# A change to a kernel

A Trainium2 kernel in raw Bass. Each change is traced through the code before it is run; then its result is given, and at the end why.

## The inputs

From the reference program:

~~~python
D_MODEL = 1024
BATCH = 1
SEQ = 256
DEPTH = 1
CHUNK = 64
LEFT_CHUNKS = 8
BAND = LEFT_CHUNKS + 1
ATTN_HEADS = 8
HEAD_DIM = 64
ATTN_WIDTH = ATTN_HEADS * HEAD_DIM
REL_MAX = 256
REL_SIZE = (CHUNK - 1) + REL_MAX + 1
SSM_WIDTH = D_MODEL // 2
SSM_GROUP = 16
SSM_GROUPS = SSM_WIDTH // SSM_GROUP
SSM_STATE = 64
DT_MIN = 0.001
DT_MAX = 0.1
N_BRANCHES = 2
IN_WIDTH = 3 * ATTN_WIDTH + SSM_WIDTH + N_BRANCHES * D_MODEL
N_EXPERTS = 32
TOP_K = 4
D_EXPERT = D_MODEL
SWIGLU_LIMIT = 7.0
SWIGLU_ALPHA = 1.702
EXPERT_BLOCK = 256
LN_EPS = 1e-5
DEEPNORM_ALPHA = (2 * DEPTH) ** 0.25
DEEPNORM_BETA = (8 * DEPTH) ** -0.25
NEG_INF = -1e30
kernel_name = "streaming_hybrid_relattn_s5_moe"
~~~

The reference program's inputs, by name, type and shape:

~~~text
x: float32 [1, 256, 1024]
ln_in_g: float32 [1024]
ln_in_b: float32 [1024]
w_in: float32 [1, 1024, 4096]
b_gate: float32 [1, 2048]
rel_bias: float32 [1, 8, 320]
lam_re: float32 [1, 32, 64]
lam_im: float32 [1, 32, 64]
log_dt: float32 [1, 32]
ssm_b_re: float32 [1, 32, 64, 16]
ssm_b_im: float32 [1, 32, 64, 16]
ssm_c_re: float32 [1, 32, 16, 64]
ssm_c_im: float32 [1, 32, 16, 64]
ssm_d: float32 [1, 512]
w_glu: float32 [1, 512, 1024]
w_up_attn: float32 [1, 512, 1024]
w_up_ssm: float32 [1, 512, 1024]
w_o: float32 [1, 1024, 1024]
ln1_g: float32 [1, 1024]
ln1_b: float32 [1, 1024]
router_w: float32 [1, 1024, 32]
router_b: float32 [1, 32]
w_gate_up: float32 [1, 32, 1024, 2048]
b_gate_up: float32 [1, 32, 2048]
w_down: float32 [1, 32, 1024, 1024]
b_down: float32 [1, 32, 1024]
ln2_g: float32 [1, 1024]
ln2_b: float32 [1, 1024]
~~~

## The kernel

This version passes the check below. Parts that the changes do not touch are left out, as marked.

~~~python
from contextlib import ExitStack
import numpy as np
import concourse.bass as bass
from concourse import mybir
F32 = mybir.dt.float32
I32 = mybir.dt.int32
U32 = mybir.dt.uint32
ALU = mybir.AluOpType
ACT = mybir.ActivationFunctionType
AX_X = mybir.AxisListType.X
P = 128
T = 256
TT = T // P
D = 1024
KD = D // P
AW = 512
KA = AW // P
HEADS, HD = 8, 64
# ... lines 19 to 23 left out
E = 32
TOPK = 4
CAP = 64
ROUNDS = T // CAP
PAIRS = E // 2
# ... lines 29 to 31 left out
ALPHA = 2.0 ** 0.25
MAGIC = 12582912.0
TWO_PI = 6.2831845
INV_2PI = float(1.0 / (2.0 * np.pi))
GELU_A, GELU_C = 0.044715, 0.7978845608028654
FAR = 1000.0
# ... lines 38 to 44 stand in the diff
        def sb(name, shape, dt=F32):
            return ctx.enter_context(nc.sbuf_tensor(name, shape, dt))
        def sem(name):
            return ctx.enter_context(nc.semaphore(name))
        gu_ring = sb("gu_ring", [P, 2, KD, 2 * D])
        dn_ring = sb("dn_ring", [P, KD, D])
        stream = [gu_ring[:, 0, 2 * s:2 * s + 2, :].rearrange("p a n -> p (a n)") for s in range(4)]
# ... lines 52 to 55 left out
        gatesT = g1[:, 12288:16384].rearrange("p (n t) -> p n t", n=16)
# ... lines 57 to 72 left out
        hT = hT_mem[:, :].rearrange("p (k t) -> p k t", k=KD)
        mixT = hT
        XT = hT_mem[:, 0:1024].rearrange("p (k c) -> p k c", k=KD)
        wide = sb("wide", [P, 2048])
        s_re = wide[:, 0:1024].rearrange("p (i t) -> p i t", i=4)
# ... lines 78 to 86 stand in the diff
        z_im = mid[:, 1024:2048].rearrange("p (i t) -> p i t", i=4)
        tmp = mid[:, 2048:3072].rearrange("p (i t) -> p i t", i=4)
        S1 = mid[:, 0:2048].rearrange("p (h k) -> p h k", h=HEADS)
        S0 = mid[:, 2048:3072].rearrange("p (h k) -> p h k", h=HEADS)
        rows = mid[:, 0:2048].rearrange("p (r d) -> p r d", r=2)
        actT = mid[:, 0:512].rearrange("p (k c) -> p k c", k=4)
        ysb = mid[:, 512:1024]
# ... lines 94 to 96 left out
        bdn = mid[:, 2048:3072]
        ln2_rows = [hT_mem[:, 1024:2048], mid[:, 2048:3072]]
        attnT_m = sb("attnT", [P, 1024])
        attnT = attnT_m[:, :].rearrange("p (j t) -> p j t", j=KA)
        GTz = attnT_m[:, :].rearrange("p (a f t) -> p a f t", a=2, f=2)
        consts = sb("consts", [P, O_END])
        ident = consts[:, O_ID:O_ID + 128]
        upper = consts[:, O_UP:O_UP + 128]
# ... lines 105 to 110 stand in the diff
        decay = sb("decay", [P, ST])
        turn = sb("turn", [P, ST])
        stat = sb("stat", [P, TT, 2, 6])
        mv = sb("mv", [P, TT, 2])
        rstd = sb("rstd", [P, TT])
        half_power = sb("half_power", [P, 1])
        negmax = sb("negmax", [P, 2, HEADS])
        psums = sb("psums", [P, 2, HEADS])
        logits = sb("logits", [P, TT, E])
        top = sb("top", [P, TT, 8])
        topi = sb("topi", [P, TT, 8], U32)
# ... lines 122 to 135 stand in the diff
        x_in = [sem(f"x_in{i}") for i in range(TT)]
        const_in, cols_in, bc_in, relb_in, rb_in = (sem(n) for n in ("const_in", "cols_in", "bc_in", "relb_in", "rb_in"))
        rw_in, lnin_in, ln1_in, bgu_in, bdn_in, ln2_in = (sem(n) for n in ("rw_in", "lnin_in", "ln1_in", "bgu_in", "bdn_in", "ln2_in"))
        w_loaded = [sem(f"w_loaded{s}") for s in range(4)]
        gu_loaded = [[sem(f"gu_loaded{a}_{k}") for k in range(KD)] for a in range(2)]
        dn_loaded = [sem(f"dn_loaded{j}") for j in range(4)]
        vec_chain, act_chain, pool_chain = sem("vec_chain"), sem("act_chain"), sem("pool_chain")
        xhat_ready, hT_psum, hT_act, hT_vec = sem("xhat_ready"), sem("hT_psum"), sem("hT_act"), sem("hT_vec")
        dt_ready, lam_ready, decay_ready, turn_ready, sin_ready, coef_ready = (
            sem(n) for n in ("dt_ready", "lam_ready", "decay_ready", "turn_ready", "sin_ready", "coef_ready"))
        ang_ready, table_ready = sem("ang_ready"), sem("table_ready")
        qz_zero, bt_ready, ct_ready, h_ready = sem("qz_zero"), sem("bt_ready"), sem("ct_ready"), sem("h_ready")
        proj_done, proj_act, proj_vec = sem("proj_done"), sem("proj_act"), sem("proj_vec")
        bu_psum, bu_used, s_ready, y_psum, y_used = (sem(n) for n in ("bu_psum", "bu_used", "s_ready", "y_psum", "y_used"))
        gelu_arg, gelu_sig, gelu_ready = sem("gelu_arg"), sem("gelu_sig"), sem("gelu_ready")
        score_psum, score_used, max_ready, exp_done, p_norm = (sem(n) for n in ("score_psum", "score_used", "max_ready", "exp_done", "p_norm"))
        pt_psum, pt_act, pt_vec, pv_psum, attn_ready = (sem(n) for n in ("pt_psum", "pt_act", "pt_vec", "pv_psum", "attn_ready"))
        mix_ready, wo_done, h1_ready, h1T_psum, h1T_act, h1T_vec = (sem(n) for n in ("mix_ready", "wo_done", "h1_ready", "h1T_psum", "h1T_act", "h1T_vec"))
# ... lines 154 to 159 stand in the diff
        p_ready, gather_psum, xt_ready = sem("p_ready"), sem("gather_psum"), sem("xt_ready")
        sel_ready, gu_done, gu_used, dn_used = sem("sel_ready"), sem("gu_done"), sem("gu_used"), sem("dn_used")
# ... lines 162 to 168 stand in the diff
        def w_in_block(c0):
            return w_in[:, c0:c0 + 512].rearrange("(k p) n -> p k n", p=P)
        blocks = [w_in_block(c) for c in (1536, 0, 512, 1024, 2048, 2560, 3072, 3584)]
        blocks += [w.rearrange("(k p) n -> p k n", p=P) for w in (w_glu, w_us, w_ua)]
        blocks += [w_o[:, c:c + 512].rearrange("(k p) n -> p k n", p=P) for c in (0, 512)]
        def bank_of(g):
            return ps[g % 2][:, 0:T]
# ... lines 176 to 186 left out
        def _(sp):
            def load_block(i):
                if i >= 4:
                    sp.wait_ge(proj_done, after_block[i - 4])
# ... lines 191 to 193 left out
                for a in range(2):
                    ks = slice(a * nk // 2, (a + 1) * nk // 2)
                    sp.dma_start(dst[:, ks, :], src[:, ks, :]).then_inc(w_loaded[i % 4], 16)
            for tt in range(TT):
                sp.dma_start(h[:, tt, :], x[tt * P:(tt + 1) * P, :]).then_inc(x_in[tt], 16)
            load_block(0)
            sp.dma_start(bc_raw, bc_d).then_inc(bc_in, 16)
            for i in range(1, 4):
                load_block(i)
            for a in range(2):
                sp.dma_start(relb[CHUNK * a:CHUNK * a + CHUNK, :, :],
                             bass.AP(tensor=rel_bias.tensor, offset=0, ap=[[1, CHUNK], [REL, HEADS], [1, 256]])).then_inc(relb_in, 16)
            for i in range(4, len(blocks)):
                load_block(i)
            def load_gu(e, a, k):
                sp.dma_start(gu_ring[:, a, k, :], gu_src(e, k)).then_inc(gu_loaded[a][k], 16)
            def load_dn(e, j):
                sp.dma_start(dn_ring[:, 2 * j:2 * j + 2, :], dn_src(e, j)).then_inc(dn_loaded[j], 16)
            sp.wait_ge(pv_psum, 2)
            sp.wait_ge(proj_done, G_US)
# ... lines 214 to 217 left out
            sp.wait_ge(proj_done, G_UA)
            load_gu(0, 0, 2)
            load_gu(0, 0, 3)
            sp.wait_ge(proj_done, G_END)
            load_gu(0, 0, 4)
            load_gu(0, 0, 5)
            sp.wait_ge(mix_ready, KD)
            load_gu(1, 1, 6)
            load_gu(1, 1, 7)
            sp.wait_ge(wo_done, 3)
            load_gu(0, 0, 6)
            load_gu(0, 0, 7)
            sp.wait_ge(wo_done, 4)
            load_gu(0, 0, 1)
            load_gu(0, 0, 0)
            def gu_loads(n, e, a):
                for i, k in enumerate(K_ORDER):
                    if i % 2 == 0:
                        sp.wait_ge(gu_used, n * KD + (i + 2 - 2 * KD))
                    sp.dma_start(gu_ring[:, a, k, :],
                                 w_gu[bass.ds(e, 1), k * P:(k + 1) * P, :].rearrange("o p n -> (o p) n")).then_inc(gu_loaded[a][k], 16)
            def dn_loads(n, e):
                for i, j in enumerate(J_ORDER):
                    if i % 2 == 0:
# ... lines 242 to 257 stand in the diff
                with sp.Fori(1, ROUNDS) as rnd:
                    with sp.Fori(0, PAIRS) as pair:
                        for a in range(2):
                            n, e = rnd * E + pair * 2 + a, pair * 2 + a
                            gu_loads(n, e, a)
# ... lines 263 to 265 left out
            for tt in range(TT):
                sp.wait_ge(out_ready, tt + 1)
                sp.dma_start(out[tt * P:(tt + 1) * P, :], h[:, tt, :]).then_inc(out_done, 16)
            sp.wait_ge(out_done, 16 * TT)
        @block.scalar
        def _(act):
            chain = [0]
            def link(ins):
                chain[0] += 1
                ins.then_inc(act_chain, 1)
                act.wait_ge(act_chain, chain[0])
            act.dma_start(cols[:, :], cols_d).then_inc(cols_in, 16)
            act.dma_start(consts[:, :], consts_d).then_inc(const_in, 16)
            act.dma_start(rwb[:, :], router_b.to_broadcast([P, E])).then_inc(rb_in, 16)
            act.wait_ge(cols_in, 16)
            act.activation(lamw[:, 0, :], cols[:, C_DT:C_DT + ST], ACT.Exp).then_inc(dt_ready, 1)
            act.wait_ge(lam_ready, 1)
            act.activation(decay[:, :], lamw[:, 1, :], ACT.Exp).then_inc(decay_ready, 1)
# ... lines 284 to 286 left out
            def tables(b):
# ... lines 288 to 291 left out
                act.activation(cosT[:, b], cosT[:, b], ACT.Copy, scale=-2.0, bias=1.0).then_inc(table_ready, 1)
            for k in (0, 1, 4, 5):
                act.wait_ge(hT_psum, k // 2 + 1)
                act.activation(hT[:, k, :], ps[4 + k // 2][:, (k % 2) * T:(k % 2) * T + T], ACT.Identity,
                               bias=cols[:, C_B + k:C_B + k + 1], scale=cols[:, C_G + k:C_G + k + 1]).then_inc(hT_act, 1)
            tables(0)
            def evac(g):
                act.wait_ge(proj_done, g + 1)
# ... lines 300 to 319 left out
                ins.then_inc(proj_act, 1)
# ... lines 321 to 329 left out
            for g in range(G_GATE + 4, G_GATE + 12):
                evac(g)
            act.wait_ge(gelu_arg, 1)
            act.activation(gel, gel, ACT.Sigmoid, scale=2.0 * GELU_C).then_inc(gelu_sig, 1)
# ... lines 334 to 349 stand in the diff
                act.activation(dst.rearrange("p h t -> p (h t)"), ps[2 + i][:, :], ACT.Copy).then_inc(pt_act, 1)
            for tt in range(TT):
                act.wait_ge(h1T_psum, 2 * tt + 2)
                act.activation(h1T[:, 4:8, tt * P:(tt + 1) * P], ps[2 * tt + 1][:, :].rearrange("p (k t) -> p k t", k=4), ACT.Copy).then_inc(h1T_act, 1)
            for a in range(TT):
                act.wait_ge(top_ready, a + 1)
# ... lines 356 to 363 stand in the diff
                for a in range(2):
                    n = it * 2 + a
                    act.wait_ge(xg_ready, n + 1)
                    act.activation(sig, xg, ACT.Sigmoid, scale=SWALPHA).then_inc(sig_ready, 1)
                    if a == 1:
                        act.wait_ge(gather_psum, it * 2 + 3)
                        act.activation(XT[:, 0:4, :].rearrange("p k c -> p (k c)"), psM[:, :], ACT.Copy).then_inc(xt_ready, 1)
                    act.wait_ge(gt_psum, n + 2)
                    act.activation(GTz[0:64, a, 0, :], psY[0:64, 0:256], ACT.Copy).then_inc(gt_ready, 1)
                    act.activation(GTz[64:128, a, 1, :], psY[64:128, 0:256], ACT.Copy).then_inc(gt_ready, 1)
                    act.wait_ge(at_psum, n + 1)
                    act.activation(actT[:, :, :].rearrange("p k c -> p (k c)"), psY[:, :], ACT.Copy).then_inc(at_ready, 1)
                    if a == 1:
                        act.wait_ge(gather_psum, it * 2 + 4)
                        act.activation(XT[:, 4:8, :].rearrange("p k c -> p (k c)"), psA[:, :], ACT.Copy).then_inc(xt_ready, 1)
            with act.Fori(0, PAIRS) as it:
                pair_work(it)
            act.wait_ge(count_ready, 1)
# ... lines 382 to 389 left out
        def _(pool):
            chain = [0]
            def link(ins):
                chain[0] += 1
                ins.then_inc(pool_chain, 1)
                pool.wait_ge(pool_chain, chain[0])
            norms = [0]
            def inverse_deviation(tt):
                norms[0] += 1
                pool.wait_ge(var_ready, norms[0])
                pool.tensor_tensor(rstd[:, tt:tt + 1], mv[:, tt, 1:2], half_power[:, :], ALU.pow).then_inc(rstd_ready, 1)
# ... lines 401 to 420 left out
            for hf in range(2):
                q, c = slice(64 * hf, 64 * hf + 64), slice(GS * hf, GS * hf + GS)
                link(pool.tensor_copy(CT[q, 0, :, c], ctw[q, 0]))
                ins = pool.tensor_scalar(CT[q, 1, :, c], ctw[q, 2], -1.0, None, ALU.mult)
                if hf == 0:
                    link(ins)
            ins.then_inc(ct_ready, 1)
# ... lines 428 to 434 stand in the diff
            pool.wait_ge(h_ready, 1)
            for r in range(2):
                pool.dma_start(rows[:, r, :], lnrows_d[2 + r:3 + r, :].to_broadcast([P, D])).then_inc(ln1_in, 16)
            pool.wait_ge(proj_done, G_END)
            pool.dma_start(rw, router_w.rearrange("(k p) e -> p k e", p=P)).then_inc(rw_in, 16)
# ... lines 440 to 445 stand in the diff
            for r in range(2):
                pool.dma_start(ln2_rows[r], lnrows_d[4 + r:5 + r, :].to_broadcast([P, D])).then_inc(ln2_in, 16)
            def pair_work(it, pair):
                for a in range(2):
                    n, e = it * 2 + a, pair * 2 + a
                    pool.wait_ge(gu_done, n + 1)
                    picked = ident.rearrange("p (q e) -> p q e", q=4)[:, :, bass.ds(e, 1)].to_broadcast([P, 4, CAP])
                    pool.tensor_tensor(sel4[a], picked, ones[:, 0:CAP].unsqueeze(1).to_broadcast([P, 4, CAP]), ALU.mult).then_inc(sel_ready, 1)
            with pool.Fori(0, PAIRS) as it:
                pair_work(it, it)
            pool.wait_ge(count_ready, 1)
# ... lines 457 to 466 left out
        def _(dve):
            chain = [0]
            def link(ins):
                chain[0] += 1
# ... lines 471 to 481 stand in the diff
                dve.tensor_scalar(mv[:, tt, 1:2], mv[:, tt, 1:2], EPS, None, ALU.add).then_inc(var_ready, 1)
                if gain is None:
# ... lines 484 to 490 stand in the diff
                dve.wait_ge(x_in[tt], 16)
                norm_rows(tt, xhat_ready)
            L = lambda i: lamw[:, i, :]
            lre, lim = cols[:, C_RE:C_RE + ST], cols[:, C_IM:C_IM + ST]
# ... lines 495 to 500 left out
            dve.tensor_tensor(turn[:, :], L(3), L(4), ALU.subtract).then_inc(turn_ready, 1)
            dve.wait_ge(turn_ready, 1)
            for k in (2, 3, 6, 7):
                dve.wait_ge(hT_psum, k // 2 + 1)
                dve.tensor_scalar(hT[:, k, :], ps[4 + k // 2][:, (k % 2) * T:(k % 2) * T + T], cols[:, C_G + k:C_G + k + 1],
                                  cols[:, C_B + k:C_B + k + 1], ALU.mult, ALU.add).then_inc(hT_vec, 1)
            def phases(b):
# ... lines 508 to 513 left out
                dve.tensor_tensor(ang, ang, tmp, ALU.subtract).then_inc(ang_ready, 1)
# ... lines 515 to 536 left out
            def ssm_block(b):
# ... lines 538 to 572 left out
                dve.tensor_tensor(s_im, s_im, tmp, ALU.add).then_inc(s_ready, 1)
                dve.wait_ge(s_ready, b + 1)
            def y_block(b):
                dve.wait_ge(y_psum, b + 1)
                dve.scalar_tensor_tensor(out=uT[:, b, :], in0=uT[:, b, :], scalar=cols[:, C_D + b:C_D + b + 1],
                                         in1=ps[6 + b // 2][:, (b % 2) * 256:(b % 2) * 256 + 256], op0=ALU.mult, op1=ALU.add).then_inc(y_used, 1)
# ... lines 579 to 591 left out
            dve.tensor_tensor(gel, gel, uT, ALU.mult).then_inc(gelu_arg, 1)
# ... lines 593 to 595 left out
            for a, Sx in ((1, S1), (0, S0)):
                for c in range(2):
# ... lines 598 to 600 left out
                    for half in range(2 * (a + 1)):
# ... lines 602 to 606 left out
                        dve.tensor_tensor(Sx[q, hh, 0:nk], src, relb[q, hh, rev], ALU.add).then_inc(score_used, 1)
            dve.wait_ge(score_used, 12)
            for a, Sx in ((0, S0), (1, S1)):
                link(dve.tensor_reduce(negmax[:, a, :], Sx, AX_X, ALU.max))
# ... lines 611 to 636 stand in the diff
                    dve.wait_ge(mix_ready, n - 1)
                dve.tensor_tensor(gel[:, n % 2, :], bank_of(G_UA + n), gatesT[:, n, :], ALU.mult).then_inc(proj_vec, 1)
                dve.wait_ge(proj_vec, 4 + 8 + n + 1)
# ... lines 640 to 690 stand in the diff
                        where = posx[:, tt, bass.ds(it_next * 2 + a, 1)]
                        dve.tensor_scalar(Pm[:, tt, CAP * a:CAP * a + CAP], slots[:, 0:CAP], where, None, ALU.is_equal).then_inc(p_ready, 1)
            for tt in range(TT):
                for a in range(2):
# ... lines 695 to 700 stand in the diff
            def pair_work(it):
                for a in range(2):
                    n = it * 2 + a
                    dve.wait_ge(gt_psum, n + 1)
# ... lines 705 to 707 left out
                    if a == 0:
                        dve.wait_ge(gather_psum, it * 2 + 2)
                        next_rows(it + 1)
                    dve.wait_ge(gu_done, n + 3)
                    dve.tensor_scalar(xg, psA[:, :], LIMIT, None, ALU.min).then_inc(xg_ready, 1)
                    dve.tensor_scalar(xl, psB[:, :], LIMIT, -LIMIT, ALU.min, ALU.max).then_inc(ab_free, 1)
                    dve.wait_ge(xg_ready, n + 1)
                    dve.wait_ge(ab_free, n + 2)
                    dve.scalar_tensor_tensor(out=xl, in0=xl, scalar=1.0, in1=xg, op0=ALU.add, op1=ALU.mult).then_inc(lin_ready, 1)
# ... lines 717 to 720 left out
                    dve.tensor_copy(ysb, psY[:, :]).then_inc(y_ready, 1)
            with dve.Fori(0, PAIRS) as it:
                pair_work(it)
            fullest = dve.value_load(cint[0:1, 0:1], min_val=0, max_val=T)
            with dve.If(fullest > CAP):
# ... lines 726 to 743 stand in the diff
            for tt in range(TT):
                pe.wait_ge(xhat_ready, tt + 1)
                for k in range(KD):
                    c = (k % 2) * 256 + tt * P
                    ins = pe.transpose(ps[4 + k // 2][:, c:c + P], h[:, tt, k * P:(k + 1) * P], ident)
                    if tt == TT - 1 and k % 2:
                        ins.then_inc(hT_psum, 1)
            pe.wait_ge(hT_act, KD // 2)
            pe.wait_ge(hT_vec, KD // 2)
            def project(g, blk, nk, lhs, rhs):
                if g in (0, G_Q, G_K, G_V, G_GATE, G_GATE + 4, G_GATE + 8, G_GATE + 12, G_GLU, G_US, G_UA):
                    pe.wait_ge(w_loaded[blk % 4], 32 * (blk // 4 + 1))
                if g >= 2:
                    pe.wait_ge(*group_read(g - 2))
                for k in range(nk):
                    ins = pe.matmul(bank_of(g), lhs(k), rhs(k), start=(k == 0), stop=(k == nk - 1))
                ins.then_inc(proj_done, 1)
# ... lines 761 to 768 left out
            def inputs_of_states(b):
                if b == 0:
                    pe.wait_ge(bt_ready, 2)
                    pe.wait_ge(proj_act, 4)
# ... lines 773 to 811 left out
            for half in range(2):
                for hd in range(4 * half, 4 * half + 4):
                    ins = pe.matmul(ps[6 + half][:, (hd % 4) * P:(hd % 4) * P + P], QZ[:, hd, 0:P], KT[:, hd // 2, 0:P], start=True, stop=True)
                ins.then_inc(score_psum, 1)
            from_h(G_GATE + 12, 7)
            wg = stream[8 % 4].rearrange("p (k n) -> p k n", k=KA)
            pe.wait_ge(gelu_ready, 1)
# ... lines 819 to 824 stand in the diff
                    c = (hd % 2) * 256
                    pe.transpose(ps[2 + i][:, c:c + P], S0[:, hd, :], ident)
                    ins = pe.transpose(ps[2 + i][:, c + P:c + 2 * P], S1[:, hd, 0:P], ident)
                ins.then_inc(pt_psum, 1)
            for i in range(2):
# ... lines 830 to 839 stand in the diff
                for hd in (2 * j, 2 * j + 1):
                    q = slice(64 * (hd % 2), 64 * (hd % 2) + 64)
                    o = ps[2 + j // 2][q, (j % 2) * 256:(j % 2) * 256 + 256]
                    pe.matmul(o, V[:, 0, hd * HD:(hd + 1) * HD], PT0[:, hd, :], start=True, stop=False, skip_group_check=True)
# ... lines 844 to 860 stand in the diff
                    ins = pe.transpose(ps[2 * tt + k // 4][:, (k % 4) * P:(k % 4) * P + P], h[:, tt, k * P:(k + 1) * P], ident)
                    if k % 4 == 3:
                        ins.then_inc(h1T_psum, 1)
            def route(tt):
                pe.wait_ge(h1T_act, tt + 1)
                pe.wait_ge(h1T_vec, tt + 1)
                for k in range(KD):
                    ins = pe.matmul(ps[4 + tt][:, 0:E], h1T[:, k, tt * P:(tt + 1) * P], rw[:, k, :], start=(k == 0), stop=(k == KD - 1))
                ins.then_inc(logit_psum, 1)
            pe.wait_ge(mix_ready, KD)
            out_projection(0, 0)
# ... lines 872 to 882 stand in the diff
            pe.matmul(ps[6][:, E:2 * E], ones[:, :], mask[:, 0, :], start=True, stop=False)
            pe.matmul(ps[6][:, E:2 * E], upper, mask[:, 1, :], start=False, stop=True)
            pe.matmul(ps[6][:, 2 * E:3 * E], ones[:, :], mask[:, 0, :], start=True, stop=False)
            pe.matmul(ps[6][:, 2 * E:3 * E], ones[:, :], mask[:, 1, :], start=False, stop=True).then_inc(pos_psum, 1)
            def gather(i, bank):
                for k in range(4 * i, 4 * i + 4):
                    for tt in range(TT):
# ... lines 890 to 908 stand in the diff
            pe.wait_ge(gtz_zero, 1)
# ... lines 910 to 918 stand in the diff
                    if a == 0:
                        pe.wait_ge(xt_ready, it * 2 + 2)
                    pe.wait_ge(ab_free, n + 1)
                    for i, k in enumerate(K_ORDER):
                        pe.wait_ge(gu_loaded[a][k], it * 16 + 16)
                        for q in range(4):
                            bank, hf = (psA, psB)[q // 2], q % 2
# ... lines 926 to 929 left out
                    for q in range(4):
                        bank, hf = (psA, psB)[q // 2], q % 2
# ... lines 932 to 939 left out
                    if a == 0:
                        pe.wait_ge(p_ready, it * 4 + 8)
                        pe.wait_ge(xt_ready, it * 2 + 2)
# ... lines 943 to 960 left out
            with pe.Fori(0, PAIRS) as it:
                pair_work(it)
            fullest = pe.value_load(cint[0:1, 0:1], min_val=0, max_val=T)
            with pe.If(fullest > CAP):
                with pe.Fori(1, ROUNDS) as rnd:
                    with pe.Fori(0, PAIRS) as pair:
# ... lines 967 to 976 stand in the diff
    c[np.arange(P), O_MASK + np.arange(P) // GS] = 1
    return c
def kernel(**inputs):
# ... lines 980 to 1000 left out
    ins, aps = {}, []
# ... lines 1002 to 1009 left out
~~~

## The check

Each version is built for the chip and then run in the instruction-level simulator with its race detector on. The run must end, and the outputs must be finite and agree with the reference within bounds. A version can fail by a data race, a semaphore race, a deadlock, NaN or inf, wrong values, a read of memory that it has not written, or a refusal by the build. The simulator fills memory that was never written with NaN and refuses most reads of bytes that still belong to an earlier tile. The race detector takes semaphore waits and drains, with what follows from them, as order. Queue order serves between TensorE's matmuls and transposes, except in the row-tile case below; on another engine it does not order a compute instruction's write after an earlier compute instruction's read, whatever the distance. It also counts as data races, when nothing orders them, two engines on one PSUM bank and 32-partition quadrant, reads included; two matmuls from different row tiles of one tiling mode into one bank and quadrant; and two Pool instructions in which different Q7 cores both read or both write the same 16 partitions, the cores being counted from each operand's start partition. A wait on an engine's compute instruction covers its earlier compute instructions. Most reads of SBUF or PSUM bytes last written under another tensor's name are refused, padding included.

## Change 1, to the kernel above

~~~diff
--- before.py
+++ after.py
@@ -38,7 +38,7 @@
 K_ORDER = [2, 3, 4, 5, 6, 7, 1, 0]
 J_ORDER = [1, 0, 2, 3]
 C_G, C_B, C_GATE, C_D, C_RE, C_IM, C_DT, C_END = 0, 8, 16, 32, 36, 52, 68, 84
-O_ID, O_UP, O_SLOT, O_TIME, O_MASK, O_END = 0, 128, 256, 384, 640, 648
+O_ID, O_UP, O_SLOT, O_TIME, O_MASK, O_ALPHA, O_END = 0, 128, 256, 384, 640, 648, 776
 def trunk_and_moe(nc, x, w_in, w_glu, w_ua, w_us, w_o, w_gu, w_dn, rel_bias, router_w, router_b,
                   cols_d, bc_d, consts_d, lnrows_d, bgu_d, bdn_d, out):
     with ExitStack() as ctx:
@@ -78,9 +78,10 @@
         s_im = wide[:, 1024:2048].rearrange("p (i t) -> p i t", i=4)
         ssmT = wide[:, 0:1024].rearrange("p (b t) -> p b t", b=4)
         gel = wide[:, 1024:2048].rearrange("p (b t) -> p b t", b=4)
-        tmpg = [gel[:, 0, :], gel[:, 1, :]]
+        tmpg = [gel[:, i, :] for i in range(4)]
         h1T = wide[:, :].rearrange("p (k t) -> p k t", k=KD)
         xg, xl, sig = wide[:, 0:512], wide[:, 512:1024], wide[:, 1024:1536]
+        Gd = wide[:, 0:TT * P].rearrange("p (a e) -> p a e", a=TT)
         sel4 = [wide[:, 1536:1792].rearrange("p (q c) -> p q c", q=4), wide[:, 1792:2048].rearrange("p (q c) -> p q c", q=4)]
         mid = sb("mid", [P, 3072])
         z_re = mid[:, 0:1024].rearrange("p (i t) -> p i t", i=4)
@@ -105,6 +106,7 @@
         slots = consts[:, O_SLOT:O_SLOT + 128]
         times = consts[:, O_TIME:O_TIME + 256]
         gmask = consts[:, O_MASK:O_MASK + 8]
+        alpha_id = consts[:, O_ALPHA:O_ALPHA + 128]
         cols = sb("cols", [P, C_END])
         posx = sb("posx", [P, TT, ROUNDS * E + 2])
         gx = sb("gx", [P, TT, ROUNDS * E])
@@ -122,14 +124,13 @@
         topf = sb("topf", [P, TT, 8])
         ex = sb("ex", [P, TT, 8])
         mask = sb("mask", [P, TT, E])
-        Gd = sb("Gd", [P, TT, E])
         rwb = sb("rwb", [P, E])
         cmax = sb("cmax", [P, 1])
         cint = sb("cint", [P, 1], I32)
         rw = attnT_m[:, 0:256].rearrange("p (k e) -> p k e", k=KD)
         oneh = attnT_m[:, 256:512].rearrange("p (a k e) -> p a k e", a=TT, k=TOPK)
         oneg = attnT_m[:, 512:768].rearrange("p (a k e) -> p a k e", a=TT, k=TOPK)
-        GdT = attnT_m[0:32, 768:1024]
+        GdT = attnT_m[:, 768:1024]
         ones = sb("ones", [P, P])
         ps = [ctx.enter_context(nc.psum_tensor(f"ps{i}", [P, 512], F32)) for i in range(8)]
         psA, psB, psY, psM = ps[4], ps[5], ps[6], ps[7]
@@ -154,6 +155,7 @@
         ln1_done = sem("ln1_done")
         logit_psum, top_ready, topexp, mask_ready, pos_psum, gd_ready, gdT_psum, gdT_ready = (
             sem(n) for n in ("logit_psum", "top_ready", "topexp", "mask_ready", "pos_psum", "gd_ready", "gdT_psum", "gdT_ready"))
+        gd_zero, bdn_zero = sem("gd_zero"), sem("bdn_zero")
         gdT_used, var_ready, rstd_ready = sem("gdT_used"), sem("var_ready"), sem("rstd_ready")
         slots_ready, count_ready, pad_ready = sem("slots_ready"), sem("count_ready"), sem("pad_ready")
         gtz_zero = sem("gtz_zero")
@@ -162,7 +164,7 @@
         pg_ready, gt_psum, gt_ready = sem("pg_ready"), sem("gt_psum"), sem("gt_ready")
         xg_ready, ab_free, lin_ready, sig_ready, act_ready = (sem(n) for n in ("xg_ready", "ab_free", "lin_ready", "sig_ready", "act_ready"))
         at_psum, at_ready, y_ready = sem("at_psum"), sem("at_ready"), sem("y_ready")
-        moe_done, out_ready, out_done = sem("moe_done"), sem("out_ready"), sem("out_done")
+        combined, out_ready, out_done = sem("combined"), sem("out_ready"), sem("out_done")
         G_U, G_Q, G_K, G_V, G_GATE, G_GLU, G_US, G_UA, G_END = 0, 4, 8, 12, 16, 32, 40, 48, 56
         after_block = [4, 8, 12, 16, 20, 24, 28, 32, 40, 48, 56]
         B_WO = 11
@@ -242,16 +244,21 @@
                         sp.wait_ge(dn_used, n * 4 + (i + 2 - 4))
                     sp.dma_start(dn_ring[:, 2 * j:2 * j + 2, :],
                                  w_dn[bass.ds(e, 1), 2 * j * P:2 * (j + 1) * P, :].rearrange("o (k p) n -> p (o k) n", p=P)).then_inc(dn_loaded[j], 16)
-            with sp.Fori(1, PAIRS - 1) as it:
+            swap = PAIRS - 3
+            with sp.Fori(1, swap) as it:
                 gu_loads(it * 2, it * 2, 0)
                 dn_loads(it * 2 - 1, it * 2 - 1)
                 gu_loads(it * 2 + 1, it * 2 + 1, 1)
                 dn_loads(it * 2, it * 2)
-            gu_loads(E - 2, E - 2, 0)
-            dn_loads(E - 3, E - 3)
-            dn_loads(E - 2, E - 2)
-            gu_loads(E - 1, E - 1, 1)
-            dn_loads(E - 1, E - 1)
+            gu_loads(2 * swap, 2 * swap, 0)
+            dn_loads(2 * swap - 1, 2 * swap - 1)
+            dn_loads(2 * swap, 2 * swap)
+            gu_loads(2 * swap + 1, 2 * swap + 1, 1)
+            dn_loads(2 * swap + 1, 2 * swap + 1)
+            with sp.Fori(swap + 1, PAIRS) as it:
+                for a in range(2):
+                    gu_loads(it * 2 + a, it * 2 + a, a)
+                    dn_loads(it * 2 + a, it * 2 + a)
             sp.wait_ge(count_ready, 1)
             fullest = sp.value_load(cint[0:1, 0:1], min_val=0, max_val=T)
             with sp.If(fullest > CAP):
@@ -334,16 +341,14 @@
             for g in range(G_GATE + 12, G_GLU):
                 evac(g)
             act.wait_ge(max_ready, 1)
-            for a, Sx in ((0, S0), (1, S1)):
-                for hd in range(HEADS):
+            for i in range(4):
+                a, Sx = ((0, S0), (1, S1))[i // 2]
+                for hd in range(4 * (i % 2), 4 * (i % 2) + 4):
                     act.activation(Sx[:, hd, :], Sx[:, hd, :], ACT.Exp, bias=negmax[:, a, hd:hd + 1],
                                    accum_out=psums[:, a, hd:hd + 1]).then_inc(exp_done, 1)
-            for i in range(4):
                 g = G_GLU + 2 * i
                 act.wait_ge(proj_done, g + 1)
-                if i >= 1:
-                    act.wait_ge(proj_vec, i)
-                act.activation(tmpg[i % 2], bank_of(g), ACT.Sigmoid).then_inc(proj_act, 1)
+                act.activation(tmpg[i], bank_of(g), ACT.Sigmoid).then_inc(proj_act, 1)
             for i in (1, 3, 5):
                 act.wait_ge(pt_psum, i + 1)
                 dst = (PT0[:, 2 * i:2 * i + 2, :] if i < 4 else PT1[:, 4 * (i - 4):4 * (i - 4) + 4, :])
@@ -356,8 +361,8 @@
                 act.activation(ex[:, a, 0:TOPK], top[:, a, 0:TOPK], ACT.Exp, bias=topf[:, a, 7:8],
                                accum_out=ex[:, a, 4:5]).then_inc(topexp, 1)
             act.wait_ge(gdT_psum, 2)
-            act.activation(GdT, ps[5][0:32, 256:512], ACT.Copy).then_inc(gdT_ready, 1)
-            for i, bank in ((0, psM), (1, psY)):
+            act.activation(GdT, psB[:, 256:512], ACT.Copy).then_inc(gdT_ready, 1)
+            for i, bank in ((0, psM), (1, psA)):
                 act.wait_ge(gather_psum, i + 1)
                 act.activation(XT[:, 4 * i:4 * i + 4, :].rearrange("p k c -> p (k c)"), bank[:, :], ACT.Copy).then_inc(xt_ready, 1)
             def pair_work(it):
@@ -428,7 +433,10 @@
             pool.wait_ge(pt_psum, 6)
             for r in range(2):
                 pool.dma_start(rows[:, r, :], lnrows_d[r:r + 1, :].to_broadcast([P, D])).then_inc(lnin_in, 16)
+            pool.memset(bdn[E:2 * E, :], 0.0).then_inc(bdn_zero, 1)
+            pool.memset(bdn[2 * E:P, :], 0.0).then_inc(bdn_zero, 1)
             pool.dma_start(bdn[0:E, :], bdn_d).then_inc(bdn_in, 16)
+            pool.wait_ge(bdn_zero, 2)
             pool.wait_ge(lnin_in, 32)
             link(pool.tensor_tensor(h[:, :, :], h[:, :, :], rows[:, 0, :].unsqueeze(1).to_broadcast([P, TT, D]), ALU.mult))
             pool.tensor_tensor(h[:, :, :], h[:, :, :], rows[:, 1, :].unsqueeze(1).to_broadcast([P, TT, D]), ALU.add).then_inc(h_ready, 1)
@@ -440,6 +448,8 @@
             for tt in range(TT):
                 inverse_deviation(tt)
             pool.wait_ge(ln1_done, TT)
+            pool.wait_ge(logit_psum, TT)
+            pool.memset(Gd, 0.0).then_inc(gd_zero, 1)
             pool.dma_start(bgu, bgu_d).then_inc(bgu_in, 16)
             pool.wait_ge(gdT_used, 4)
             pool.memset(GTz, 0.0).then_inc(gtz_zero, 1)
@@ -471,11 +481,15 @@
                 ins.then_inc(vec_chain, 1)
                 dve.wait_ge(vec_chain, chain[0])
             norms = [0]
-            def norm_rows(tt, signal, gain=None, shift=None):
+            def norm_rows(tt, signal, gain=None, shift=None, halves=None):
+                halves = halves or [h[:, tt, i * 512:(i + 1) * 512] for i in range(2)]
                 for i in range(2):
-                    ins = dve.bn_stats(stat[:, tt, i, :], h[:, tt, i * 512:(i + 1) * 512])
+                    if signal is ln1_done:
+                        dve.wait_ge(wo_done, 2 * tt + i + 1)
+                        link(dve.scalar_tensor_tensor(out=halves[i], in0=halves[i], scalar=ALPHA, in1=ps[4 + 2 * tt + i][:, :],
+                                                      op0=ALU.mult, op1=ALU.add))
                     chain[0] += 1
-                    ins.then_inc(vec_chain, 1)
+                    dve.bn_stats(stat[:, tt, i, :], halves[i]).then_inc(vec_chain, 1)
                 dve.wait_ge(vec_chain, chain[0])
                 norms[0] += 1
                 link(dve.bn_aggr(mv[:, tt, :], stat[:, tt, :, :].rearrange("p a b -> p (a b)")))
@@ -484,7 +498,12 @@
                     dve.wait_ge(rstd_ready, norms[0])
                     dve.tensor_scalar(h[:, tt, :], h[:, tt, :], mv[:, tt, 0:1], rstd[:, tt:tt + 1], ALU.subtract, ALU.mult).then_inc(signal, 1)
                 else:
-                    link(dve.scalar_tensor_tensor(out=h[:, tt, :], in0=h[:, tt, :], scalar=mv[:, tt, 0:1], in1=gain, op0=ALU.subtract, op1=ALU.mult))
+                    for i in range(2):
+                        v = slice(512 * i, 512 * i + 512)
+                        chain[0] += 1
+                        dve.scalar_tensor_tensor(out=h[:, tt, v], in0=halves[i], scalar=mv[:, tt, 0:1], in1=gain[:, v],
+                                                 op0=ALU.subtract, op1=ALU.mult).then_inc(vec_chain, 1)
+                    dve.wait_ge(vec_chain, chain[0])
                     dve.wait_ge(rstd_ready, norms[0])
                     dve.scalar_tensor_tensor(out=h[:, tt, :], in0=h[:, tt, :], scalar=rstd[:, tt:tt + 1], in1=shift, op0=ALU.mult, op1=ALU.add).then_inc(signal, 1)
             for tt in range(TT):
@@ -611,26 +630,32 @@
             dve.tensor_scalar(negmax[:, :, :], negmax[:, :, :], -1.0, None, ALU.mult).then_inc(max_ready, 1)
             dve.wait_ge(gelu_sig, 1)
             dve.tensor_tensor(uT, uT, gel, ALU.mult).then_inc(gelu_ready, 1)
+            for i in range(4):
+                g = G_GLU + 2 * i + 1
+                dve.wait_ge(proj_done, g + 1)
+                dve.wait_ge(proj_act, G_GLU + i + 1)
+                dve.tensor_tensor(ssmT[:, i, :], bank_of(g), tmpg[i], ALU.mult).then_inc(proj_vec, 1)
             dve.wait_ge(exp_done, 2 * HEADS)
             link(dve.reciprocal(psums[:, :, :], psums[:, :, :]))
             for a, Sx in ((0, S0), (1, S1)):
                 dve.tensor_tensor(Sx, Sx, psums[:, a, :].unsqueeze(2).to_broadcast([P, HEADS, P * (a + 1)]), ALU.mult).then_inc(p_norm, 1)
-            for i in range(4):
-                g = G_GLU + 2 * i + 1
-                dve.wait_ge(proj_done, g + 1)
-                dve.wait_ge(proj_act, G_GLU + i + 1)
-                dve.tensor_tensor(ssmT[:, i, :], bank_of(g), tmpg[i % 2], ALU.mult).then_inc(proj_vec, 1)
+            dve.wait_ge(proj_act, G_GLU + 4)
+            def gated_ssm(n):
+                dve.wait_ge(proj_done, G_US + n + 1)
+                dve.tensor_tensor(mixT[:, n, :], bank_of(G_US + n), gatesT[:, 8 + n, :], ALU.mult).then_inc(proj_vec, 1)
+            for n in range(4):
+                gated_ssm(n)
             for i in (0, 2, 4):
                 dve.wait_ge(pt_psum, i + 1)
                 dst = (PT0[:, 2 * i:2 * i + 2, :] if i < 4 else PT1[:, 4 * (i - 4):4 * (i - 4) + 4, :])
                 dve.tensor_copy(dst.rearrange("p h t -> p (h t)"), ps[2 + i][:, :]).then_inc(pt_vec, 1)
-            dve.wait_ge(proj_act, G_GLU + 4)
-            for n in range(8):
-                dve.wait_ge(proj_done, G_US + n + 1)
-                dve.tensor_tensor(mixT[:, n, :], bank_of(G_US + n), gatesT[:, 8 + n, :], ALU.mult).then_inc(proj_vec, 1)
+            gated_ssm(4)
+            gated_ssm(5)
             for i in range(2):
                 dve.wait_ge(pv_psum, i + 1)
                 dve.tensor_copy(attnT[:, 2 * i:2 * i + 2, :].rearrange("p j t -> p (j t)"), ps[2 + i][:, :]).then_inc(attn_ready, 1)
+            gated_ssm(6)
+            gated_ssm(7)
             for n in range(8):
                 dve.wait_ge(proj_done, G_UA + n + 1)
                 if n >= 2:
@@ -640,51 +665,46 @@
                 dve.tensor_tensor(mixT[:, n, :], mixT[:, n, :], gel[:, n % 2, :], ALU.add).then_inc(mix_ready, 1)
             dve.wait_ge(h_ready, 1)
             dve.wait_ge(ln1_in, 32)
-            for tt in range(TT):
-                for hf in range(2):
-                    v = slice(hf * 512, hf * 512 + 512)
-                    dve.wait_ge(wo_done, 2 * tt + hf + 1)
-                    chain[0] += 1
-                    dve.scalar_tensor_tensor(out=h[:, tt, v], in0=h[:, tt, v], scalar=ALPHA, in1=ps[4 + 2 * tt + hf][:, :],
-                                             op0=ALU.mult, op1=ALU.add).then_inc(vec_chain, 1)
-                dve.wait_ge(vec_chain, chain[0])
+            def new_h(tt):
                 norm_rows(tt, ln1_done, rows[:, 0, :], rows[:, 1, :])
                 dve.wait_ge(ln1_done, tt + 1)
                 dve.wait_ge(h1T_psum, 2 * tt + 1)
                 dve.tensor_copy(h1T[:, 0:4, tt * P:(tt + 1) * P], ps[2 * tt][:, :].rearrange("p (k t) -> p k t", k=4)).then_inc(h1T_vec, 1)
-            dve.wait_ge(rb_in, 16)
-            for a in range(TT):
+            iota_e = times[:, 0:E].unsqueeze(1).to_broadcast([P, TOPK, E])
+            def choose(a):
                 dve.wait_ge(logit_psum, a + 1)
                 link(dve.tensor_tensor(logits[:, a, :], ps[4 + a][:, 0:E], rwb[:, :], ALU.add))
                 link(dve.max(top[:, a, :], logits[:, a, :]))
                 link(dve.max_index(topi[:, a, :], top[:, a, :], logits[:, a, :]))
-                link(dve.tensor_copy(topf[:, a, 0:7], topi[:, a, 0:7]))
+                chain[0] += 1
+                dve.tensor_copy(topf[:, a, 0:7], topi[:, a, 0:7]).then_inc(vec_chain, 1)
                 dve.tensor_scalar(topf[:, a, 7:8], top[:, a, 0:1], -1.0, None, ALU.mult).then_inc(top_ready, 1)
-            dve.wait_ge(top_ready, TT)
-            iota_e = times[:, 0:E].unsqueeze(1).to_broadcast([P, TOPK, E])
-            for a in range(TT):
+                dve.wait_ge(vec_chain, chain[0])
                 link(dve.tensor_tensor(oneh[:, a], iota_e, topf[:, a, 0:TOPK].unsqueeze(2).to_broadcast([P, TOPK, E]), ALU.is_equal))
                 dve.tensor_reduce(mask[:, a, :], oneh[:, a].rearrange("p k e -> p e k"), AX_X, ALU.add).then_inc(mask_ready, 1)
-            dve.wait_ge(topexp, TT)
-            for a in range(TT):
+            def gates(a):
+                dve.wait_ge(topexp, a + 1)
                 link(dve.reciprocal(ex[:, a, 5:6], ex[:, a, 4:5]))
                 link(dve.tensor_scalar(ex[:, a, 0:TOPK], ex[:, a, 0:TOPK], ex[:, a, 5:6], None, ALU.mult))
                 link(dve.tensor_tensor(oneg[:, a], oneh[:, a], ex[:, a, 0:TOPK].unsqueeze(2).to_broadcast([P, TOPK, E]), ALU.mult))
-                dve.tensor_reduce(Gd[:, a, :], oneg[:, a].rearrange("p k e -> p e k"), AX_X, ALU.add).then_inc(gd_ready, 1)
+            new_h(0)
+            dve.wait_ge(rb_in, 16)
+            choose(0)
+            gates(0)
+            new_h(1)
+            choose(1)
+            gates(1)
+            dve.wait_ge(gd_zero, 1)
+            for a in range(TT):
+                dve.tensor_reduce(Gd[:, a, 0:E], oneg[:, a].rearrange("p k e -> p e k"), AX_X, ALU.add).then_inc(gd_ready, 1)
             dve.wait_ge(mask_ready, TT)
             dve.wait_ge(pos_psum, 1)
             for a in range(TT):
-                link(dve.scalar_tensor_tensor(out=logits[:, a, :], in0=mask[:, a, :], scalar=FAR,
-                                              in1=ps[6][:, a * E:(a + 1) * E], op0=ALU.mult, op1=ALU.add))
-            for r in range(ROUNDS):
-                ins = dve.tensor_scalar(posx[:, :, r * E:(r + 1) * E], logits[:, :, :], -FAR - CAP * r, None, ALU.add)
-                link(ins) if r == 0 else ins.then_inc(slots_ready, 1)
-            dve.wait_ge(gd_ready, TT)
-            for r in range(ROUNDS):
-                dve.tensor_copy(gx[:, :, r * E:(r + 1) * E], Gd[:, :, :]).then_inc(slots_ready, 1)
-            dve.memset(posx[:, :, ROUNDS * E:], -FAR).then_inc(slots_ready, 1)
-            dve.wait_ge(ln1_done, TT)
-            dve.wait_ge(h1T_psum, 4)
+                chain[0] += 1
+                dve.scalar_tensor_tensor(out=logits[:, a, :], in0=mask[:, a, :], scalar=FAR,
+                                         in1=ps[6][:, a * E:(a + 1) * E], op0=ALU.mult, op1=ALU.add).then_inc(vec_chain, 1)
+            dve.wait_ge(vec_chain, chain[0])
+            link(dve.tensor_scalar(posx[:, :, 0:E], logits[:, :, :], -FAR, None, ALU.add))
             def next_rows(it_next):
                 for tt in range(TT):
                     for a in range(2):
@@ -695,6 +715,12 @@
                     dve.tensor_scalar(Pm[:, tt, CAP * a:CAP * a + CAP], slots[:, 0:CAP], posx[:, tt, a:a + 1], None, ALU.is_equal).then_inc(p_ready, 1)
             link(dve.tensor_reduce(cmax[:, :], ps[6][:, 2 * E:3 * E], AX_X, ALU.max))
             dve.tensor_copy(cint[:, :], cmax[:, :]).then_inc(count_ready, 1)
+            for r in range(1, ROUNDS):
+                dve.tensor_scalar(posx[:, :, r * E:(r + 1) * E], logits[:, :, :], -FAR - CAP * r, None, ALU.add).then_inc(slots_ready, 1)
+            dve.wait_ge(gd_ready, TT)
+            for r in range(ROUNDS):
+                dve.tensor_copy(gx[:, :, r * E:(r + 1) * E], Gd[:, :, 0:E]).then_inc(slots_ready, 1)
+            dve.memset(posx[:, :, ROUNDS * E:], -FAR).then_inc(slots_ready, 1)
             dve.wait_ge(slots_ready, 2 * ROUNDS)
             dve.wait_ge(count_ready, 1)
             dve.memset(cmax[:, :], 0.0).then_inc(ab_free, 1)
@@ -726,18 +752,13 @@
                 with dve.Fori(1, ROUNDS) as rnd:
                     with dve.Fori(0, PAIRS) as pair:
                         pair_work(rnd * PAIRS + pair)
+                dve.wait_ge(combined, 2 * E * ROUNDS)
             with dve.Else():
                 dve.nop()
-            dve.wait_ge(moe_done, 1)
             dve.wait_ge(ln2_in, 32)
             for tt in range(TT):
-                for hf in range(2):
-                    v = slice(hf * 512, hf * 512 + 512)
-                    chain[0] += 1
-                    dve.scalar_tensor_tensor(out=h[:, tt, v], in0=h[:, tt, v], scalar=ALPHA, in1=ps[2 * tt + hf][:, :],
-                                             op0=ALU.mult, op1=ALU.add).then_inc(vec_chain, 1)
-                dve.wait_ge(vec_chain, chain[0])
-                norm_rows(tt, out_ready, ln2_rows[0], ln2_rows[1])
+                dve.wait_ge(combined, 2 * E - 1 + tt)
+                norm_rows(tt, out_ready, ln2_rows[0], ln2_rows[1], [ps[2 * tt + i][:, :] for i in range(2)])
         @block.tensor
         def _(pe):
             pe.wait_ge(const_in, 16)
@@ -819,6 +840,12 @@
             for i in range(4):
                 for g, c in ((G_GLU + 2 * i, AW + i * P), (G_GLU + 2 * i + 1, i * P)):
                     project(g, 8, KA, lambda k: wg[:, k, c:c + P], lambda k: uT[:, k, :])
+            wu = stream[9 % 4].rearrange("p (k n) -> p k n", k=KA)
+            def up_ssm(n):
+                project(G_US + n, 9, KA, lambda k: wu[:, k, n * P:(n + 1) * P], lambda k: ssmT[:, k, :])
+            pe.wait_ge(proj_vec, 4)
+            for n in range(4):
+                up_ssm(n)
             pe.wait_ge(p_norm, 2)
             for i in range(4):
                 for hd in (2 * i, 2 * i + 1):
@@ -830,10 +857,8 @@
                 for hd in range(4 * i, 4 * i + 4):
                     ins = pe.transpose(ps[6 + i][:, (hd % 4) * P:(hd % 4) * P + P], S1[:, hd, P:2 * P], ident)
                 ins.then_inc(pt_psum, 1)
-            wu = stream[9 % 4].rearrange("p (k n) -> p k n", k=KA)
-            pe.wait_ge(proj_vec, 4)
-            for n in range(8):
-                project(G_US + n, 9, KA, lambda k: wu[:, k, n * P:(n + 1) * P], lambda k: ssmT[:, k, :])
+            up_ssm(4)
+            up_ssm(5)
             pe.wait_ge(pt_act, 3)
             pe.wait_ge(pt_vec, 3)
             for j in range(4):
@@ -844,17 +869,20 @@
                     ins = pe.matmul(o[:, P:2 * P], V[:, 1, hd * HD:(hd + 1) * HD], PT1[:, hd, :], start=False, stop=True, skip_group_check=True)
                 if j % 2:
                     ins.then_inc(pv_psum, 1)
+            up_ssm(6)
+            up_ssm(7)
             pe.wait_ge(attn_ready, 2)
             wa = stream[10 % 4].rearrange("p (k n) -> p k n", k=KA)
             for n in range(8):
                 project(G_UA + n, 10, KA, lambda k: wa[:, k, n * P:(n + 1) * P], lambda k: attnT[:, k, :])
-            def out_projection(tt, hf):
+            def out_projection(tt, hf, ks=range(KD)):
                 blk = B_WO + hf
                 pe.wait_ge(w_loaded[blk % 4], 32 * (blk // 4 + 1))
                 wo = stream[blk % 4].rearrange("p (k n) -> p k n", k=KD)
-                for k in range(KD):
+                for k in ks:
                     ins = pe.matmul(ps[4 + 2 * tt + hf][:, :], mixT[:, k, tt * P:(tt + 1) * P], wo[:, k, :], start=(k == 0), stop=(k == KD - 1))
-                ins.then_inc(wo_done, 1)
+                if k == KD - 1:
+                    ins.then_inc(wo_done, 1)
             def transpose_h1(tt):
                 pe.wait_ge(ln1_done, tt + 1)
                 for k in range(KD):
@@ -872,11 +900,15 @@
             out_projection(0, 1)
             out_projection(1, 0)
             transpose_h1(0)
-            out_projection(1, 1)
+            out_projection(1, 1, range(4))
             pe.wait_ge(rw_in, 16)
             route(0)
+            out_projection(1, 1, range(4, KD))
             transpose_h1(1)
             route(1)
+            for tt in range(TT):
+                for hf in range(2):
+                    pe.matmul(ps[2 * tt + hf][:, :], alpha_id, h[:, tt, hf * 512:(hf + 1) * 512], start=True, stop=False, skip_group_check=True)
             pe.wait_ge(mask_ready, TT)
             pe.wait_ge(pad_ready, 1)
             pe.matmul(ps[6][:, 0:E], upper, mask[:, 0, :], start=True, stop=True)
@@ -890,19 +922,19 @@
                         ins = pe.matmul(bank[:, (k % 4) * P:(k % 4) * P + P], h[:, tt, k * P:(k + 1) * P], Pm[:, tt, :],
                                         start=(tt == 0), stop=(tt == TT - 1), skip_group_check=True)
                 ins.then_inc(gather_psum, 1)
+            pe.wait_ge(gd_ready, TT)
+            for tt in range(TT):
+                pe.transpose(psB[:, 256 + tt * P:256 + (tt + 1) * P], Gd[:, tt, :], ident).then_inc(gdT_psum, 1)
             pe.wait_ge(p_ready, 4)
             gather(0, psM)
-            pe.wait_ge(gd_ready, TT)
-            for tt in range(TT):
-                pe.transpose(ps[5][0:E, 256 + tt * P:256 + (tt + 1) * P], Gd[:, tt, :], ident).then_inc(gdT_psum, 1)
-            pe.wait_ge(count_ready, 1)
-            gather(1, psY)
+            gather(1, psA)
             pe.wait_ge(gdT_ready, 1)
             pe.wait_ge(bdn_in, 16)
+            pe.wait_ge(bdn_zero, 2)
             for tt in range(TT):
                 for hf in range(2):
-                    pe.matmul(ps[2 * tt + hf][:, :], GdT[:, tt * P:(tt + 1) * P], bdn[0:E, hf * 512:(hf + 1) * 512],
-                              start=True, stop=False, skip_group_check=True).then_inc(gdT_used, 1)
+                    pe.matmul(ps[2 * tt + hf][:, :], GdT[:, tt * P:(tt + 1) * P], bdn[:, hf * 512:(hf + 1) * 512],
+                              start=False, stop=False, skip_group_check=True).then_inc(gdT_used, 1)
             pe.sem_inc(gu_done, 2)
             pe.sem_inc(gt_psum, 1)
             pe.wait_ge(bgu_in, 16)
@@ -910,9 +942,10 @@
             def combine(a, n):
                 pe.wait_ge(y_ready, n + 1)
                 pe.wait_ge(gt_ready, n * 2 + 2)
-                for hf in range(2):
-                    for tt in range(TT):
-                        pe.matmul(ps[2 * tt + hf][:, :], GTz[:, a, hf, tt * P:(tt + 1) * P], ysb, start=False, stop=False, skip_group_check=True)
+                for tt in range(TT):
+                    for hf in range(2):
+                        ins = pe.matmul(ps[2 * tt + hf][:, :], GTz[:, a, hf, tt * P:(tt + 1) * P], ysb, start=False, stop=False, skip_group_check=True)
+                    ins.then_inc(combined, 1)
             def pair_work(it):
                 for a in range(2):
                     n = it * 2 + a
@@ -967,10 +1000,10 @@
                         pair_work(rnd * PAIRS + pair)
             with pe.Else():
                 pe.nop()
-            pe.matmul(psB[0:32, 0:32], ident[:, 0:32], ident[:, 0:32], start=True, stop=True, skip_group_check=True).then_inc(moe_done, 1)
 def _consts():
     c = np.zeros((P, O_END), np.float32)
     c[:, O_ID:O_ID + 128] = np.eye(P)
+    c[:, O_ALPHA:O_ALPHA + 128] = np.eye(P) * ALPHA
     c[:, O_UP:O_UP + 128] = np.triu(np.ones((P, P)), 1)
     c[:, O_SLOT:O_SLOT + 128] = np.tile(np.arange(CAP), 2)[None]
     c[:, O_TIME:O_TIME + 256] = np.arange(T)[None]
~~~

### Trace

**1. The hunks, in order.**
- Constants: `O_ALPHA` = 648, `O_END` = 776.
- `tmpg` grows to four slices of `gel`. `Gd` moves onto `wide[:, 0:256]`. `alpha_id` is a new view, and the private `Gd` goes.
- `GdT` takes all partitions. New semaphores `gd_zero`, `bdn_zero`; `combined` replaces `moe_done`.
- SP: the swap point of the MoE load order moves from the last pair to pair `PAIRS - 3`.
- ACT: exps interleaved with four GLU sigmoids; `GdT` from `psB`; second gather read from `psA`.
- Pool: zero `bdn[32:128]`, zero `Gd`.
- DVE: `norm_rows` takes the residual and halves; GLU and SSM products move; `new_h`, `choose`, `gates` are called per token tile; slots reordered; tail reads PSUM.
- PE: `up_ssm` split 4/2/2; `out_projection(1, 1)` split around `route(0)`; `alpha_id` matmuls open ps[0..3]; `Gd` transposes and gathers moved; `combine` counts `combined`.

**2. SBUF space.** `Gd` as its own tensor was 2·32·4 = 256 bytes; `consts` gains 128·4 = 512 bytes. Net growth is 256 bytes per partition. Several allocations are left out, so the total cannot be formed.

**3. Do the GLU slices collide?** ACT writes `tmpg[i]` after `act.wait_ge(proj_done, g + 1)`, and PE began GLU only after `gelu_ready`, which the DVE instruction reading `gel` raises. The old values are therefore read. DVE reads `tmpg[i]` after `proj_act` reaches G_GLU+i+1. The later write `gel[:, n % 2, :]` follows `proj_done` of the G_UA groups, and PE passed `pe.wait_ge(proj_vec, 4)` before those. This closes.

**4. Can the attention interleave stall?** PE runs `up_ssm(0..3)`. Bank reuse at `up_ssm(2)` presumably needs the DVE read of G_US+0 (`group_read` is left out). DVE reaches `gated_ssm(0)` after `p_norm`, which needs `exp_done` 16. ACT's exps in group i precede its wait on G_GLU+2i, and PE makes those groups without needing `p_norm`. The six groups of PT transposes follow, then `up_ssm(4)` and `(5)`, needing reads 2 and 3, which DVE does before its PT copies. PV comes next; `up_ssm(6)` and `(7)` need reads 4 and 5, which DVE does before waiting for `pv_psum`. No cycle here. `proj_vec` still totals 4+8 before the G_UA wait of `4 + 8 + n + 1`.

**5. `bdn` zeros.** The memsets cover partitions 32–63 and 64–127 and the DMA covers 0–31, so all 128 rows are written. They follow `pool.wait_ge(pt_psum, 6)`, after PE's reads of `S0`, which owned those bytes. PE waits for both `bdn_in` and `bdn_zero`.

**6. New `norm_rows`, first call for LN1 (tt = 0).** The half i = 0 waits `wo_done` ≥ 1, i = 1 waits ≥ 2. Each residual update is linked before its `bn_stats`; `dve.wait_ge(vec_chain, chain[0])` covers both statistics before `bn_aggr`. Pool's `inverse_deviation(0)` stands before its wait `ln1_done, TT`, so `rstd` arrives. The last instruction raises `ln1_done` to 1. PE, after `out_projection(1, 0)`, runs `transpose_h1(0)` on that, raising `h1T_psum` to 2 (k = 3 and k = 7).

**7. `choose(0)`.** DVE copies h1T's lower half, raising `h1T_vec` to 1. ACT's loop, tt = 0, waits `h1T_psum` ≥ 2, copies the upper half, raises `h1T_act` to 1. PE runs `route(0)`, into ps[4], which DVE has finished with by `ln1_done` 1; `logit_psum` becomes 1. DVE adds, takes maxima, writes `topf` and raises `top_ready` to 1. The `tensor_copy` into `topf` is covered by the following `vec_chain` wait before `oneh` reads it. `mask_ready` becomes 1.

**8. `gates(0)`: who supplies `topexp` 1?** Its first line is `dve.wait_ge(topexp, a + 1)`, so DVE stands at `topexp` ≥ 1. Only ACT's activation on `ex` raises it. In ACT's stream that activation stands in `for a in range(TT)`, after the whole loop `for tt in range(TT): act.wait_ge(h1T_psum, 2 * tt + 2)`. That loop is printed and no hunk touches it.

ACT has finished tt = 0, so its next instruction is the wait for `h1T_psum` ≥ 4. The value is 2. `top_ready` being 1 does not help, because ACT has not reached that wait. The Trainium skill's architecture page gives each engine its own instruction stream and program counter, so a wait in ACT's stream holds back the activations behind it.

**9. Who raises `h1T_psum` to 4?** The two missing increments come from `transpose_h1(1)` on PE, whose first line is `pe.wait_ge(ln1_done, tt + 1)`, that is `ln1_done` ≥ 2. PE gets through `route(0)` and the second half of `out_projection(1, 1)` (`wo_done` = 4) and stops there.

`ln1_done` is raised once per LN1 `norm_rows` call. Its second increment is in `new_h(1)`, which DVE issues after `gates(0)`. DVE is at `topexp` ≥ 1.

The cycle is: DVE waits ACT (`topexp`), ACT waits PE (`h1T_psum` 4), PE waits DVE (`ln1_done` 2).

**10. Does anything break the cycle?** Could other instructions raise these semaphores? The printed increments of `topexp`, `h1T_psum` and `ln1_done` are only those named. Pool is at its second `inverse_deviation`, waiting for `var_ready`, also from `new_h(1)`. SP raises none of the three. In the old order both residual tiles were normalised before any `topexp` wait (`dve.wait_ge(topexp, TT)` came after both), so ACT's two-copy loop could finish. The stall does not depend on data or timing.

**11. Remaining places, briefly.** `slots_ready` totals 3 + 4 + 1 = 8 = `2 * ROUNDS`. The `Gd` memset follows `logit_psum` ≥ 2, after PE's last read of h1T. The `alpha_id` matmuls follow `route(1)`, whose waits cover both evacuations of ps[0..3]. `combined` reaches 2 per expert, 64 per round; the tail waits 63 and 64. None of these is reached before the stall.

**12. Weighing.** Steps 3 to 7 show no race ahead of the stall. The wait cycle of steps 8 and 9 is met on every schedule in the first `gates(0)` call. A space refusal from 256 more bytes remains a small unknown. The forecast is a deadlock among DVE, ACT and PE.

Verdict before the run: it deadlocks (chance of passing: 2 in 100).

### Result

The version deadlocked.

~~~text
DeadlockException: Deadlock detected!
simulate(): machine quiescent with 34 timeline(s) still parked — deadlock:
  core 0 I-1036: parked on SemWait { wait: SyncWait { sync_type: semaphore, id: 195, ant_name: Some("var_ready"), wait_mode: sem_ge_imm, wait_value: Some(4), wait_reg: None }, receive_overhead_ns: 35 }
  core 0 I-1565: parked on SemWait { wait: SyncWait { sync_type: semaphore, id: 186, ant_name: Some("topexp"), wait_mode: sem_ge_imm, wait_value: Some(1), wait_reg: None }, receive_overhead_ns: 7 }
  core 0 I-2562: parked on SemWait { wait: SyncWait { sync_type: semaphore, id: 183, ant_name: Some("ln1_done"), wait_mode: sem_ge_imm, wait_value: Some(2), wait_reg: None }, receive_overhead_ns: 29 }
[cut]
~~~

## Trying a fix

Steps 8 to 10 found this fault. I-1565 is DVE in `gates(0)` at `topexp` 1, I-2562 is PE in `transpose_h1(1)` at `ln1_done` 2, and I-1036 is Pool at `var_ready` 4. The message is cut before ACT's `h1T_psum` 4. ACT must supply tile 0's exponential before tile 1's copy.

~~~diff
--- before.py
+++ after.py
@@ -357,8 +357,7 @@
                 act.wait_ge(h1T_psum, 2 * tt + 2)
                 act.activation(h1T[:, 4:8, tt * P:(tt + 1) * P], ps[2 * tt + 1][:, :].rearrange("p (k t) -> p k t", k=4), ACT.Copy).then_inc(h1T_act, 1)
-            for a in range(TT):
-                act.wait_ge(top_ready, a + 1)
-                act.activation(ex[:, a, 0:TOPK], top[:, a, 0:TOPK], ACT.Exp, bias=topf[:, a, 7:8],
-                               accum_out=ex[:, a, 4:5]).then_inc(topexp, 1)
+                act.wait_ge(top_ready, tt + 1)
+                act.activation(ex[:, tt, 0:TOPK], top[:, tt, 0:TOPK], ACT.Exp, bias=topf[:, tt, 7:8],
+                               accum_out=ex[:, tt, 4:5]).then_inc(topexp, 1)
             act.wait_ge(gdT_psum, 2)
             act.activation(GdT, psB[:, 256:512], ACT.Copy).then_inc(gdT_ready, 1)
~~~

ACT now copies tile 0, waits for `top_ready` 1 and raises `topexp` before it waits for `h1T_psum` 4. `choose(0)` needs only ACT's first copy, and `choose(1)` only its second, so the new wait closes no cycle. All counts and the space stay as they were. The remaining risk is a fault in the gathers, the `combined` counts or the PSUM tail, which no run has reached; the printed waits there look sufficient. Chance of passing: 86 in 100.

The patched version passed the check.

The pass confirms that the ring is gone and that the gathers, the `combined` counts and the PSUM tail hold in the simulator on the path that the check took; whether it entered the branch `fullest > CAP` is not shown, and the patched version was not run on a chip. The cause's "must supply" holds only while `gates(0)` stays before `new_h(1)`: moving it behind that call would also break the ring, but give up part of the change. The patch cures the fault and gives up no overlap that this order of DVE allowed.

## Why change 1 failed

The rule that decides comes from the Trainium skill's architecture page: each engine has its own instruction stream and synchronises with the others only through semaphores. A signal that stands behind a wait in its own stream cannot help to satisfy that wait.

The ACT loops stand unchanged in the first kernel. There both tiles were normalised before `dve.wait_ge(topexp, TT)`, so ACT could finish its copies. The Trainium skill's hang-debugging page lists unsatisfiable waits as a cause, so a chip would hang too (not run).

The trace in hindsight. Steps 8 and 9 decided it, and they hold. Step 10's Pool wait recounts to 4: two increments of `var_ready` from the first norm, one from `new_h(0)`, one missing. Step 11's counts hold: 3 + 4 + 1 = 8, and 2 · 32 = 64.

Step 2 could form no total, and step 4 guessed at `group_read`, which is left out. The first result settles for this version that it fits, since it was built, and that the attention stage does not stall; it does not show what `group_read` returns. The patched version's pass settles step 11's remaining accesses in the simulator only.

To carry over. When a change makes one engine handle tiles one at a time, look at every engine it waits on, including loops that the diff leaves alone. That engine must issue its signal for tile 0 before any wait of its own that can be met only after the first engine has received that signal, such as the wait for tile 1 here.
